# A change to a kernel

A Trainium2 kernel in raw Bass. Each change is traced through the code before it is run; then its result is given, and at the end why.

## The inputs

From the reference program:

~~~python
D_MODEL = 2048
BATCH = 1
SEQ = 256
DEPTH = 2
HEAD_DIM = 128
N_SLOTS = D_MODEL // HEAD_DIM
N_EVEN = (DEPTH + 1) // 2
N_ODD = DEPTH // 2
NSA_HEADS = 8
NSA_GROUPS = 2
NSA_HPG = NSA_HEADS // NSA_GROUPS
CMP_BLOCK = 32
CMP_STRIDE = 16
CMP_HIDDEN = 256
SEL_BLOCK = 64
SEL_TOP_N = 16
WINDOW = 512
MLA_HEADS = 8
MLA_Q_RANK = 512
MLA_KV_RANK = 256
MLA_NOPE = 128
MLA_ROPE = 64
MLA_V = 128
DSA_HEADS = 16
DSA_KV_HEADS = 4
IDX_HEADS = 16
IDX_DIM = 64
IDX_ROPE = 32
DSA_TOPK_MAX = 256
REL_BUCKETS = 32
REL_MAX_DIST = 128
FFN_HIDDEN = 4096
CONV_WIDTH = 3
ROPE_THETA = 10000.0
EPS = 1e-6
Q_BLOCK = 128
NEG = -1e30
FORCE = 1e9
EVEN_COLS = NSA_HEADS * HEAD_DIM + 6 * NSA_GROUPS * HEAD_DIM + 3 * NSA_HEADS + MLA_Q_RANK + MLA_KV_RANK + MLA_ROPE
EVEN_OUT = NSA_HEADS * HEAD_DIM + MLA_HEADS * MLA_V
ODD_COLS = DSA_HEADS * HEAD_DIM + 2 * DSA_KV_HEADS * HEAD_DIM + IDX_HEADS * IDX_DIM + IDX_DIM + IDX_HEADS
ODD_OUT = DSA_HEADS * HEAD_DIM
~~~

The reference program's inputs, by name, type and shape:

~~~text
x: float32 [1, 256, 2048]
c: float32 [1, 2048]
rel_bias: float32 [32, 16]
ada_w: float32 [2, 2, 2048, 6144]
ada_b: float32 [2, 2, 6144]
norm_g: float32 [2, 2, 2048]
ev_w_in: float32 [1, 2048, 3416]
ev_w_out: float32 [1, 2048, 2048]
nsa_qk_g: float32 [1, 2, 128]
cmp_pe: float32 [1, 2, 32, 128]
cmp_w1: float32 [1, 2, 4096, 256]
cmp_b1: float32 [1, 2, 256]
cmp_w2: float32 [1, 2, 256, 128]
cmp_b2: float32 [1, 2, 128]
mla_q_norm_g: float32 [1, 512]
mla_kv_norm_g: float32 [1, 256]
mla_w_uq: float32 [1, 512, 1536]
mla_w_ukv: float32 [1, 256, 2048]
mla_nope_g: float32 [1, 2, 128]
mla_rope_g: float32 [1, 2, 64]
od_w_in: float32 [1, 2048, 4176]
od_w_out: float32 [1, 2048, 2048]
dsa_qk_g: float32 [1, 2, 128]
ffn_w_up: float32 [2, 2048, 8192]
ffn_conv_w: float32 [2, 3, 8192]
ffn_conv_b: float32 [2, 8192]
ffn_w_down: float32 [2, 4096, 2048]
~~~

## The kernel

This version passes the check below. Parts that the changes do not touch are left out, as marked.

~~~python
import math
from contextlib import ExitStack, contextmanager
import numpy as np
import concourse.bass as bass
from concourse import mybir
F32 = mybir.dt.float32
F32R = mybir.dt.float32r
ALU = mybir.AluOpType
ACT = mybir.ActivationFunctionType
AX_X = mybir.AxisListType.X
P = 128
D = 2048
S = 256
ST = S // P
KT = D // P
HD = 128
# ... lines 17 to 23 stand in the diff
NCMP = S // CMP_STRIDE - 1
FFN = 4096
FT = FFN // P
# ... lines 27 to 39 left out
NB = 512
UK = 1
LATENT = E_COLS - E_GATE
EV_BLOCKS = ((E_KV, NB), (E_KV + NB, NB), (E_KV + 2 * NB, NB), (E_GATE, LATENT // 2), (E_GATE + LATENT // 2, LATENT // 2), (0, NB), (NB, NB))
# ... lines 44 to 48 left out
RING = 8
UNIT = UK * NB
ROWS = {}
# ... lines 52 to 101 left out
        self.handle, self.n = handle, 0
class Lane:
    def __init__(self, eng):
        self.eng, self.last = eng, None
    def done(self, ins, sig):
        ins.then_inc(sig.handle, 1)
        sig.n = sig.n + 1
        self.last = (sig, sig.n)
    def after(self):
        if self.last is not None:
            self.eng.wait_ge(self.last[0].handle, self.last[1])
    @contextmanager
    def loop(self, start, end, per, tail):
        base = {s: s.n for s in per}
        assert base[tail] > 0
        self.after()
        with self.eng.Fori(start, end) as i:
            for s, k in per.items():
                s.n = base[s] + (i - start) * k
            self.last = (tail, tail.n)
            yield i
        for s, k in per.items():
            s.n = base[s] + k * (end - start)
        self.last = (tail, tail.n)
# ... lines 126 to 128 left out
    at, native, plan, skipped = 0, 0, {}, {}
# ... lines 130 to 144 left out
def trunk_program(nc, x, c, rel_bias, ada_w, ada_b, norm_g, ev_w_in, ev_w_out, nsa_qk_g, cmp_pe, cmp_w1, cmp_b1,
# ... lines 146 to 148 left out
    PLAN, SKIPPED = weight_plan()
    MIX, MIX_LATE = even_middle()
    assert len(MIX + MIX_LATE) == PLAN["ev_out"] - PLAN["ev_mid"]
    def mix_end(*unit):
        return PLAN["ev_mid"] + (MIX + MIX_LATE).index(unit) + 1
    def nth(name, u, k):
        return UK * (PLAN[name] + u - SKIPPED[name]) + k + 1
    PAIRS_BEFORE = {(0, "in"): 0, (1, "in"): 8, (1, "out"): 16, (2, "in"): 32, (3, "in"): 40, (3, "out"): 48}
    GATE_SUMS = (0, 2, 3, 5, 6)
    ctx = ExitStack()
    with ctx:
        def sb(name, shape, dt=F32):
            return ctx.enter_context(nc.sbuf_tensor(name, shape, dt))
        def sem(name):
            return ctx.enter_context(nc.semaphore(name))
# ... lines 164 to 172 stand in the diff
        ring_hi = sb("ring_hi", [P, RING, UNIT], F32R)
        with nc.sbuf_tensor("ring", [P, RING, UNIT], F32) as ring:
            pass
        ring_lo = sb("ring_lo", [P, RING, UNIT], F32R)
        con = sb("con", [P, C_COLS])
        prm = sb("prm", [P, PRM])
        ropeg = sb("ropeg", [P, 2 * ROPE])
        ones = sb("ones", [P, P])
        cs = sb("cs", [P, KT])
        cs_now = sb("cs_now", [P, 6])
        cw_now = sb("cw_now", [P, 2, 4, 2, 4])
        modc = sb("modc", [P, 2, KT])
        xst = sb("xst", [P, 4, ST])
        st = sb("st", [P, 64])
        nmx = sb("nmx", [P, 3, 2])
        sm = sb("sm", [P, 3, 2])
        rw = sb("rw", [P, 3, 2])
        cbias = sb("cbias", [P, ST, NCMP, NSA_H])
        gs = sb("gs", [P, 3])
# ... lines 192 to 199 stand in the diff
            ("side", [P, 7168], F32),
            ("kT", [P, 4, S], F32), ("kpT", [ROPE, S], F32), ("qT", [P, 2, S], F32), ("knT", [P, S], F32),
            ("qpT", [ROPE, S], F32),
            ("L", [P, 4, 3 * P], F32),
            ("PT", [P, 2, 3 * P], F32))
        _, first_ring = layout(("below_first_ring", [P, NORMED + 7168], F32), ("first_ring", [P, 2, D], F32))
        _, hT_hi = layout(("below_hT_hi", [P, SPLIT], F32), ("hT_hi", [P, KT, S], F32R))
        actF, = layout(("actF", [P, FT * S], F32))
# ... lines 208 to 218 stand in the diff
        valid = con[:, C_VALID:C_VALID + ST]
        ev = wide[:, 0:ST * E_COLS].rearrange("p (t n) -> p t n", t=ST)
        od = wide[:, 0:ST * O_COLS].rearrange("p (t n) -> p t n", t=ST)
# ... lines 222 to 239 left out
        quarters = hT[:, 0:2, :]
# ... lines 241 to 245 left out
        isc = side[:, 1792:1792 + 384]
        iwk = side[:, 2176:2176 + 384]
        _, selm, ident_r = layout(("below_selm", [P, NORMED + 2560], F32), ("selm", [P, 3 * P], F32R),
# ... lines 249 to 259 stand in the diff
        x_in = sem("x_in")
        rows_in = sem("rows_in")
        c_in, buckets_in = sem("c_in"), sem("buckets_in")
        landed = [sem(f"landed{s}") for s in range(RING)]
# ... lines 264 to 266 left out
        unit_used = sig("unit_used")
        dve_s = sig("dve_s")
        ada_used = sig("ada_used")
        acc_clear = sig("acc_clear")
        sums_done, sums_row, cols_done = sig("sums_done"), sig("sums_row"), sig("cols_done")
        hi_ok, lo_ok = sig("hi_ok"), sig("lo_ok")
        h_hi, h_lo = sig("h_hi"), sig("h_lo")
        prm_T = sig("prm_T")
        prm_ok = sig("prm_ok")
        cs_ok, ones_ok = sig("cs_ok"), sig("ones_ok")
        modc_ok = sig("modc_ok")
        xsq, xsd, xn_ok, xn_act = sig("xsq"), sig("xsd"), sig("xn_ok"), sig("xn_act")
        xT = sig("xT")
        hT_act, hT_dve = sig("hT_act"), sig("hT_dve")
# ... lines 281 to 286 stand in the diff
        (ev_sq, ev_var, ev_nrm, gates_raw, gates_ok, ek_T, ek_ok, flat_ok, hid_ok, kc_T, kc_sq, kc_var, kc_ok, kcT_ok,
         vc_ok, mla_out, mla_sq, mla_var, mla_nrm) = (sig(n) for n in (
             "ev_sq", "ev_var", "ev_nrm", "gates_raw", "gates_ok", "ek_T", "ek_ok", "flat_ok", "hid_ok", "kc_T", "kc_sq",
             "kc_var", "kc_ok", "kcT_ok", "vc_ok", "mla_out", "mla_sq", "mla_var", "mla_nrm"))
        (od_sq, od_var, od_nrm, dk_T, dk_ok, irope, ik_T, ik_ok, iq_T, iq_ok, idx_mm, irel, isum) = (sig(n) for n in (
            "od_sq", "od_var", "od_nrm", "dk_T", "dk_ok", "irope", "ik_T", "ik_ok", "iq_T", "iq_ok", "idx_mm", "irel", "isum"))
        sel_ok, ident_ok = sig("sel_ok"), sig("ident_ok")
        quarter_ok, fold_mm = sig("quarter_ok"), sig("fold_mm")
        bias_mm, bias_ok = sig("bias_mm"), sig("bias_ok")
        block = ctx.enter_context(nc.Block())
        def wsrc(w, k0, kn, c0, n):
            return w[k0 * P:(k0 + kn) * P, c0:c0 + n] if isinstance(c0, int) else w[k0 * P:(k0 + kn) * P, bass.ds(c0, n)]
        n_params = [0]
        STAGE_IN = ("ev_in", "up0", "od_in", "up1")
        FIRST_MOD, DIRECT = 2 * KT, 4
# ... lines 302 to 304 left out
        MOD_PASS = ([], GATE4 + TWO, [], GATE4)
# ... lines 306 to 310 left out
            return FIRST_MOD + 3 * KT * n
        def first_used(n):
            return first_mod(n) - DIRECT
# ... lines 314 to 320 stand in the diff
            return aring[:, m % 2, :], ada_landed[m % 2], FIRST_MOD // 4 + (m - FIRST_MOD) // 2
        CLEARED = (2, 5, 8, 11, 12)
        EV_MEANS = ((0, 8), (8, 14), (16, 24), (24, 32))
        def gate_cols(n, j):
            if n == 1:
                return hT[:, 2 * j:2 * j + 2, :].rearrange("p k s -> p (k s)")
            return acc[:, 2, j * NB:(j + 1) * NB]
# ... lines 328 to 393 left out
        def _(sp):
# ... lines 395 to 415 left out
            for dst, src in ((con[:, :], k_con), (fold4, k_fold),
# ... lines 417 to 419 left out
                sp.dma_start(dst, src).then_inc(params_in, 16)
            sp.dma_start(x_sb[:, :, :], x.rearrange("o (t p) n -> p (o t) n", p=P)).then_inc(x_in, 16)
            def unit(idx, u, src, dst):
                if not (isinstance(idx, int) and idx < RING):
                    sp.wait_ge(unit_used.handle, idx - (RING - 1))
                sp.dma_start(dst, src).then_inc(landed[u % RING], 16)
            def matrix(first, w, units, c0, n, idx_extra=0):
                for u in range(units):
                    g = first + u
                    src = wsrc(w, u * UK, UK, c0, n).rearrange("(k p) n -> p k n", p=P)
                    dst = ring[:, g % RING, 0:UK * n].rearrange("p (k n) -> p k n", k=UK)
# ... lines 431 to 468 left out
            for b in range(4):
                sp.wait_ge(res_out.handle, 3 * 4 + b + 1)
                sp.dma_start(out.rearrange("o (t p) n -> p (o t) n", p=P)[:, :, b * NB:(b + 1) * NB],
                             x_sb[:, :, b * NB:(b + 1) * NB]).then_inc(out_stored, 16)
            sp.wait_ge(out_stored, 64)
        @block.gpsimd
        def _(pool):
# ... lines 476 to 484 left out
            def load(m, n, t, k, extra=0):
                slot, landed_, _ = mod_slot(m)
                slots = 4 if m < FIRST_MOD else 2
                if not (isinstance(extra, int) and m < slots):
                    pool.wait_ge(ada_used.handle, extra + (m - slots + 1) - (DIRECT if m >= FIRST_MOD else 0))
# ... lines 490 to 538 left out
        def pe_attention(pe, lane, att, product, in_front):
# ... lines 540 to 615 left out
            def values(n):
                kind, h = units[n]
                q = qh[n]
                first, last = n in att.first_of, n in att.last_of
# ... lines 620 to 662 left out
        def _(pe):
            lane = Lane(pe)
            def wait_unit(u, extra=0):
                pe.wait_ge(landed[u % RING], extra * (16 // RING) + 16 * (u // RING + 1))
# ... lines 667 to 679 left out
            def bias_bank(b):
                nc.tensor.matmul(ps[:, b, :].rearrange("p (s h) -> p s h", h=SLOTS), ident,
                                 causal[:, b * 32:(b + 1) * 32].unsqueeze(2).broadcast_to([P, 32, SLOTS]), start=True, stop=False,
                                 skip_group_check=True)
# ... lines 684 to 695 left out
            def column_sums(n):
                pe.wait_ge(ones_ok.handle, 1)
                for t in range(2):
                    pe.wait_ge(ada_used.handle, first_used(n) - 1 + t)
# ... lines 700 to 702 left out
                if n == 0:
                    pe.wait_ge(cs_ok.handle, 1)
                    for m in range(FIRST_MOD - DIRECT, FIRST_MOD):
# ... lines 706 to 708 left out
                        for j in range(4):
                            ins = nc.tensor.matmul(ps[32 * j:32 * j + 1, sums_bank(n) + t, :], cs[:, k:k + 1], slot[:, j * NB:(j + 1) * NB],
                                                   start=False, stop=k == KT - 1)
                lane.done(ins, sums_done)
            def column_turn(n):
                pe.wait_ge(sums_row.handle, n + 1)
                for t in range(2):
                    for j in range(4):
                        ins = nc.tensor.transpose(ps[:, sums_bank(n) + t, j * P:(j + 1) * P], mrow[:, t, j * P:(j + 1) * P], ident)
                lane.done(ins, cols_done)
            def normed(n, banks):
                for b in banks:
                    if n == 0:
                        pe.wait_ge(xn_ok.handle, 2 * (b // 2 + 1))
                    else:
                        pe.wait_ge(xn_ok.handle, 2 + 6 * n + (1, 2, 4, 6)[b // 2])
                        if b < 4:
# ... lines 726 to 732 stand in the diff
                        for t in range(ST):
                            ins = nc.tensor.transpose(ps[:, turn_bank(n, b), k * S + t * P:k * S + (t + 1) * P],
                                                      xn[:, t, (2 * b + k) * P:(2 * b + k + 1) * P], ident)
                    lane.done(ins, xT)
            def parts_of(hi, lo):
                return tuple((lambda k, t, x=x: x[:, k, t * P:(t + 1) * P]) for x in (hi, lo))
            def parts_of_heads(att):
                return (lambda k, t: head_hi(att, att.kt.index(k), t)), (lambda k, t: hT_lo[:, k, t * P:(t + 1) * P])
            h_parts, act_parts = parts_of(hT_hi, hT_lo), parts_of(act_hi, act_lo)
            def rows_block(name, first, units, n, bank, left, extra=0, pairs_before=None, part=None):
                for u in range(*(part or (0, units))):
                    g = PLAN[name] + first + u
                    if pairs_before is not None:
                        pe.wait_ge(h_lo.handle, pairs_before + u // 2 + 1)
                    w_hi, w_lo = (r[:, g % RING, 0:UK * n].rearrange("p (k n) -> p k n", k=UK)
                                  for r in (ring_hi, ring_lo))
                    for k in range(UK):
                        start, stop = u == 0 and k == 0, u == units - 1 and k == UK - 1
                        pe.wait_ge(hi_ok.handle, extra * UK + nth(name, first + u, k))
                        for t in range(ST):
                            o = ps[:, bank + t, 0:n]
                            hi, lo = (x(u * UK + k, t) for x in left)
                            nc.tensor.matmul(o, hi, w_hi[:, k, :], start=start, stop=False)
                            nc.tensor.matmul(o, lo, w_hi[:, k, :], start=False, stop=False)
                        pe.wait_ge(lo_ok.handle, extra * UK + nth(name, first + u, k))
# ... lines 758 to 760 left out
            def gate_rows(n, js=range(4)):
                pe.wait_ge(ada_used.handle, first_used(n) + GATE_UNITS[n])
# ... lines 763 to 773 left out
            def head_product(name, att, left):
                def product(q, b):
                    kt, at, start, stop = att.kt[q], 2 * q + b, q == 0, q == KT - 1
                    w_hi, w_lo = (x[:, (PLAN[name] + at) % RING, :] for x in (ring_hi, ring_lo))
                    pe.wait_ge(hi_ok.handle, nth(name, at, 0))
                    for t in range(ST):
                        hi, lo = (x(kt, t) for x in left)
                        nc.tensor.matmul(ps[:, 2 * b + t, :], hi, w_hi, start=start, stop=False)
                        nc.tensor.matmul(ps[:, 2 * b + t, :], lo, w_hi, start=False, stop=False)
                    pe.wait_ge(lo_ok.handle, nth(name, at, 0))
# ... lines 784 to 792 left out
            def heads_out(name, n, att):
# ... lines 794 to 804 left out
                rows_block(name, 3 * KT, KT, NB, 0, left, part=(7, 12))
                column_turn(n + 1)
                rows_block(name, 3 * KT, KT, NB, 0, left, part=(12, KT))
                keep_warm(n)
            def down(name, n):
                rows_block(name, 0, FT, NB, 0, act_parts, pairs_before=PAIRS_BEFORE[n, "out"])
                pe.wait_ge(up_pair.handle, 32 * (n // 2 + 1))
                gate_rows(n)
                rows_block(name, FT, FT, NB, 2, act_parts)
                for b in range(2):
                    pe.wait_ge(res_out.handle, 4 * n + 1 + b)
                    if b == 0 or n == 3:
                        rows_block(name, FT * (2 + b), FT, NB, 2 * b, act_parts)
                    else:
                        pe.wait_ge(gate_ok.handle, 4 * (n + 1))
                        column_sums(n + 1)
                        rows_block(name, FT * (2 + b), FT, NB, 2 * b, act_parts, part=(0, 6))
                        column_turn(n + 1)
                        rows_block(name, FT * (2 + b), FT, NB, 2 * b, act_parts, part=(6, FT))
# ... lines 824 to 855 stand in the diff
            def even_in():
                def beside(i):
                    if i == 30:
# ... lines 859 to 864 left out
                        lane.done(ins, ek_T)
                    if i == 76:
# ... lines 867 to 872 left out
                        lane.done(ins, ek_T)
# ... lines 874 to 890 left out
            def even_mixer():
# ... lines 892 to 903 left out
                def mix(units):
                    for kind, a, u in units:
# ... lines 906 to 922 left out
                        else:
                            w = ring[:, g % RING, :].rearrange("p (k n) -> p k n", k=UK)
                            first, tiles = (0, Q_RANK // P) if a < 3 else (12, KV_RANK // P)
                            for k in range(UK):
                                kt = u * UK + k
# ... lines 928 to 950 left out
            def odd_in():
# ... lines 952 to 964 left out
                def beside(i):
# ... lines 966 to 979 left out
                    if i == 112:
# ... lines 981 to 986 left out
                        lane.done(ins, dk_T)
                for part in ((0, 2), (2, 4), (4, KT)):
                    rows_block("od_in", 0, KT, NB, 0, h_parts, pairs_before=PAIRS_BEFORE[2, "in"], part=part)
                    if part[0] < 4:
                        normed(2, (6 + part[0] // 2,))
# ... lines 992 to 1003 left out
                heads_out("od_out", 2, ODA)
            for n in range(4):
                normed(n, range(3))
# ... lines 1007 to 1013 stand in the diff
                elif n == 2:
                    odd_in()
# ... lines 1016 to 1022 stand in the diff
            lane = Lane(act)
            def run(sig_, out_, in_, f, chain=False, **kw):
                if chain:
                    lane.after()
                ins = nc.scalar.activation(out_, in_, f, **kw)
                if sig_ is not None:
                    lane.done(ins, sig_)
            def x_squares(b, scratch=sgate, half=None):
                for t in range(ST):
# ... lines 1032 to 1035 left out
                    run(xsq, scratch[:, 0:2, :].rearrange("p b s -> p (b s)"), x_sb[:, t, b * NB:(b + 1) * NB], ACT.Square, chain=True,
                        scale=D ** -0.5, accum_out=xst[:, b, t:t + 1])
# ... lines 1038 to 1041 left out
            run(cs_ok, cs[:, :], cs[:, :], ACT.Silu)
            act.wait_ge(x_in, 16)
            for b in range(4):
                x_squares(b, hT)
            x_norm(0)
            act.wait_ge(xsd.handle, 2)
            for b in range(4):
                cols = slice(b * NB, (b + 1) * NB)
                for t in range(ST):
                    run(xn_ok, xn[:, t, cols], x_sb[:, t, cols], ACT.Copy, scale=xst[:, 0, t:t + 1])
            for i, b in enumerate(BIAS_BANKS):
                act.wait_ge(bias_mm.handle, i + 1)
                run(bias_ok, bias[:, :, b * 32:(b + 1) * 32], ps[:, b, :].rearrange("p (s h) -> p h s", h=SLOTS), ACT.Copy)
            def high(name, u, extra=0, w=UNIT):
                g = PLAN[name] + u
                act.wait_ge(landed[g % RING], extra * (16 // RING) + 16 * (g // RING + 1))
                for k in range(UK):
                    part = slice(k * w // UK, (k + 1) * w // UK)
                    run(hi_ok, ring_hi[:, g % RING, part], ring[:, g % RING, part], ACT.Copy)
            def highs(name, u0, u1, extra=0, w=UNIT):
                for u in range(u0, u1):
# ... lines 1063 to 1069 stand in the diff
                else:
                    x_squares(3, half=n)
                    x_norm(n)
                    act.wait_ge(xsd.handle, 2 * n + 2)
                    for b in range(2):
                        cols = slice(b * NB, (b + 1) * NB)
                        run(xn_act, xn[:, 1, cols], x_sb[:, 1, cols], ACT.Copy, scale=xst[:, 0, 1:2])
                act.wait_ge(modc_ok.handle, 2 * (n + 1))
                for b in range(8):
                    if b % 2 == 0:
                        act.wait_ge(xT.handle, 8 * n + b + 1)
                        for k in range(2):
                            kt = 2 * b + k
                            run(hT_act, hT[:, kt, :], ps[:, turn_bank(n, b), k * S:(k + 1) * S], ACT.Identity,
                                bias=modc[:, 0, kt:kt + 1], scale=modc[:, 1, kt:kt + 1])
                        act.wait_ge(hT_act.handle, hT_act.n)
                    else:
                        act.wait_ge(hT_dve.handle, 8 * n + b + 1)
                    run(h_hi, hT_hi[:, 2 * b:2 * b + 2, :], hT[:, 2 * b:2 * b + 2, :], ACT.Copy)
                    if b == 3 and n > 0:
                        highs(STAGE_IN[n], 4, AHEAD)
# ... lines 1091 to 1111 left out
            def down(name, n, next_name):
                units = FT
                for u in range(units // 2):
                    act.wait_ge(up_pair.handle, 32 * (n // 2) + turns_for(u))
                    run(h_hi, act_hi[:, 2 * u:2 * u + 2, :], act_pair(u), ACT.Copy)
# ... lines 1117 to 1123 stand in the diff
                    run(None, root[:, :], ones[:, 0:1], ACT.Sqrt)
                highs(name, units + AHEAD, units + AHEAD + 10)
                for b in range(3):
# ... lines 1127 to 1137 left out
            def squares(sig_, col, src, width):
                run(sig_, scr[:, 0:width], src, ACT.Square, chain=True, scale=width ** -0.5, accum_out=st[:, col:col + 1])
            def attention(att, name, in_front):
# ... lines 1141 to 1157 left out
                def exps(n):
                    kind, h = units[n]
                    act.wait_ge(att.l_ok.handle, n + 1)
                    for t, off, nk in ((1, 0, S), (0, S, P)):
                        if kind == "cmp":
                            off, nk = t * NCMP, NCMP
                        run(att.p_ok if t == 0 else None, L[:, n % 4, off:off + nk], L[:, n % 4, off:off + nk], ACT.Exp, scale=-1.0,
                            bias=nmx[:, n % 3, t:t + 1], accum_out=sm[:, n % 3, t:t + 1])
# ... lines 1166 to 1174 left out
                def rounded(n):
                    q = head_at(att, n, LAG + 2)
                    if q is not None:
                        act.wait_ge(att.o_ok.handle, n - LAG - 1)
                        raw = hT[:, att.kt[q], :]
# ... lines 1180 to 1195 left out
            def even_in():
                def blk(j):
                    c0, n = EV_BLOCKS[j]
                    act.wait_ge(unit_used.handle, PLAN["ev_in"] + KT * (j + 1))
                    for t in range(ST):
                        run(proj_out if t == 1 else None, ev[:, t, c0:c0 + n], ps[:, 2 * (j % 2) + t, 0:n], ACT.Copy)
                def head_squares(c0, heads, col):
                    for t in range(ST):
                        lane.after()
                        for h in range(heads):
                            run(ev_sq, side[:, 3584 + h * HD:3584 + (h + 1) * HD], ev[:, t, c0 + h * HD:c0 + (h + 1) * HD], ACT.Square,
                                scale=HD ** -0.5, accum_out=st[:, col + heads * t + h:col + heads * t + h + 1])
# ... lines 1208 to 1235 left out
            def even_mixer():
# ... lines 1237 to 1250 left out
                def hidden(a):
                    act.wait_ge(fold_mm.handle, a + 1)
                    for hc in range(2):
                        col = ROWS["b1"][0] + 2 * a + hc
                        run(hid_ok, hid[:, a, hc, :], ps[:, 7, (2 * a + hc) * 32:(2 * a + hc) * 32 + NSA_G * NCMP], ACT.Gelu_apprx_tanh,
                            bias=prm[:, col:col + 1])
                def quarter(a):
                    act.wait_ge(unit_used.handle, mix_end("cmp", a, 15))
                    run(quarter_ok, quarters[:, a, :], ps[:, 4 + a, 0:CMP_HID], ACT.Copy)
                def mla_evict(b):
                    act.wait_ge(unit_used.handle, mix_end("mla", b, 3 if b < 3 else 1))
# ... lines 1262 to 1306 left out
            def odd_in():
                def blk(j):
                    c0, n = OD_BLOCKS[j]
                    act.wait_ge(unit_used.handle, PLAN["od_in"] + KT * (j + 1))
                    for t in range(ST):
                        run(proj_out if t == 1 else None, od[:, t, c0:c0 + n], ps[:, 2 * (j % 2) + t, 0:n], ACT.Copy)
                    if j in OD_NORMED:
                        lane.after()
                        for t in range(ST):
                            for h in range(4):
                                col = 8 * OD_NORMED.index(j) + 4 * t + h
                                run(od_sq, squared[:, 4 * t + h, :], od[:, t, c0 + h * HD:c0 + (h + 1) * HD], ACT.Square,
                                    scale=HD ** -0.5, accum_out=st[:, col:col + 1])
# ... lines 1320 to 1333 left out
                for i in range(AHEAD, len(OD_BLOCKS) * KT):
                    high("od_in", i, w=UK * OD_BLOCKS[i // KT][1])
                    if i == 30:
                        run(ident_ok, ident_r[:, :], ident, ACT.Copy)
                    p, at = divmod(i - 65, 3)
                    if at == 0 and 0 <= p <= IDX_H // 2:
                        if p == 0:
                            act.wait_ge(ik_T.handle, 1)
                            run(ik_ok, ikT, ps[:, 6, 0:S], ACT.Copy)
# ... lines 1343 to 1351 left out
                    if i == 118:
                        act.wait_ge(dk_T.handle, 1)
                        for j in range(DSA_KV):
                            run(dk_ok, dsa_kT[:, :, j * HD:(j + 1) * HD],
                                ps[:, 4 + j // 2, (j % 2) * S:(j % 2 + 1) * S].rearrange("p (t s) -> p t s", t=ST), ACT.Copy,
# ... lines 1357 to 1386 stand in the diff
                act.wait_ge(unit_used.handle, PLAN[name] + 16 * KT)
            highs("ev_in", 0, AHEAD)
            for n in range(4):
                normed(n)
# ... lines 1391 to 1398 left out
                else:
                    up(f"up{n // 2}", n // 2)
                    down(f"down{n // 2}", n, "od_in" if n == 1 else None)
        @block.vector
        def _(dve):
            lane = Lane(dve)
            v = nc.vector
            def put(ins, sig_=None):
                lane.done(ins, sig_ if sig_ is not None else dve_s)
            def mod_unit(m, t, col, extra=0):
                slot, landed_, before = mod_slot(m)
                dve.wait_ge(landed_, extra * (4 if m < FIRST_MOD else 8) + 16 * (before + 1))
# ... lines 1411 to 1441 left out
            def loop_unit(n, j, i):
                t, _, k = MOD_PASS[n][j]
# ... lines 1444 to 1460 left out
            def normed(n):
                if n == 0:
                    squares_sum(n)
                dve.wait_ge(xsq.handle, 9 * n + 8)
                lane.after()
                put(v.tensor_tensor(xst[:, 0, :], xst[:, 0, :], xst[:, 3, :], ALU.add), xsd)
                dve.wait_ge(xsq.handle, 9 * n + 9)
                put(v.reciprocal(xst[:, 0, :], xst[:, 0, :]), xsd)
                if n == 0:
                    return
                lane.after()
                for b in range(4):
                    for t in range(ST if b >= 2 else 1):
                        cols = slice(b * NB, (b + 1) * NB)
                        put(v.tensor_scalar(xn[:, t, cols], x_sb[:, t, cols], xst[:, 0, t:t + 1], None, ALU.mult), xn_ok)
            def low(name, u, extra=0, w=UNIT):
                g = (PLAN[name] + u) % RING
                for k in range(UK):
                    part = slice(k * w // UK, (k + 1) * w // UK)
                    dve.wait_ge(hi_ok.handle, extra * UK + nth(name, u, k))
# ... lines 1481 to 1490 left out
            def columns(n):
                dve.wait_ge(cols_done.handle, n + 1)
                shift, scale = (ps[:, sums_bank(n) + t, :].rearrange("p (b g r) -> p g b r", b=4, g=4)[:, :, :, 0] for t in range(2))
# ... lines 1494 to 1497 left out
            def modulate(n):
# ... lines 1499 to 1501 left out
                before = PAIRS_BEFORE[n, "in"]
                for b in range(1, 8, 2):
                    dve.wait_ge(xT.handle, 8 * n + b + 1)
                    for k in range(2):
                        kt = 2 * b + k
# ... lines 1507 to 1516 left out
            def residual(name, n, units, b):
# ... lines 1518 to 1520 left out
                dve.wait_ge(unit_used.handle, PLAN[name] + units * (2 if heads and b == 0 else b + 1))
# ... lines 1522 to 1548 left out
            def down(name, n, next_name):
                before, units = PAIRS_BEFORE[n, "out"], FT
                for u in range(units // 2):
                    low_pair(before + u, act_lo[:, 2 * u:2 * u + 2, :], act_pair(u), act_hi[:, 2 * u:2 * u + 2, :])
# ... lines 1553 to 1560 stand in the diff
                def more(u0, u1):
                    for u in range(u0, u1):
                        low(name, u)
# ... lines 1564 to 1643 left out
            def even_in():
                H2 = ROPE // 2
                def flat_keys():
                    dve.wait_ge(ek_T.handle, 1)
                    for a in range(2):
                        for g in range(NSA_G):
                            for hh in range(2):
                                src = ps[:, 6 + a, g * S + 16 * hh:g * S + 16 * hh + 240].rearrange("p (j l) -> p j l", l=16)
                                dst = flat[:, a, 16 * hh:16 * hh + 16, g * NCMP:(g + 1) * NCMP].rearrange("p l j -> p j l")
# ... lines 1653 to 1748 left out
            def odd_in():
# ... lines 1750 to 1804 left out
                for i in range(AHEAD, len(OD_BLOCKS) * KT):
# ... lines 1806 to 1824 left out
                    if i == 109:
                        lane.after()
                        put(v.tensor_scalar(selm[:, :], iwk, TAKEN / 2, NEG, ALU.is_gt, ALU.mult), sel_ok)
                    if i >= 74 and (i - 74) % KT == 0:
                        mean_squares(OD_NORMED[(i - 74) // KT])
                    if i >= 80 and (i - 80) % KT == 0:
                        scale_block(OD_NORMED[(i - 80) // KT])
# ... lines 1832 to 1851 stand in the diff
                cw4 = prm[:, CW_COL + f * 6 * FT:CW_COL + (f + 1) * 6 * FT].rearrange("p (j g t) -> p j g t", j=3, g=2)
                cb3 = prm[:, CB_COL + f * 2 * FT:CB_COL + (f + 1) * 2 * FT].rearrange("p (g t) -> p g t", g=2)
                sums_cleared(n)
                def four(i, step, at):
                    return slice(at, at + 4) if isinstance(i, int) else bass.ds(i * step + at, 4)
                def one_pass(i):
                    loop_cs(n, i)
                    j = 0
                    for s in range(2):
                        first = isinstance(i, int) and s == 0
                        put(v.tensor_copy(cw_now[:, s, 0:3, :, :], cw4[:, :, :, four(i, 8, 4 * s)]), cw_ok)
                        put(v.tensor_copy(cw_now[:, s, 3, :, :], cb3[:, :, four(i, 8, 4 * s)]), cw_ok)
# ... lines 1864 to 1878 stand in the diff
            lows("ev_in", 0, AHEAD)
            for n in range(4):
                if n > 0:
                    normed(n)
# ... lines 1883 to 1891 left out
                else:
                    up(f"up{n // 2}", n // 2)
# ... lines 1894 to 1907 left out
~~~

## The check

Each version is built for the chip and then run in the instruction-level simulator with its race detector on. The run must end, and the outputs must be finite and agree with the reference within bounds. A version can fail by a data race, a semaphore race, a deadlock, NaN or inf, wrong values, a read of memory that it has not written, or a refusal by the build. The simulator fills memory that was never written with NaN and refuses most reads of bytes that still belong to an earlier tile. The race detector takes semaphore waits and drains, with what follows from them, as order. Queue order serves between TensorE's matmuls and transposes, except in the row-tile case below; on another engine it does not order a compute instruction's write after an earlier compute instruction's read, whatever the distance. It also counts as data races, when nothing orders them, two engines on one PSUM bank and 32-partition quadrant, reads included; two matmuls from different row tiles of one tiling mode into one bank and quadrant; and two Pool instructions in which different Q7 cores both read or both write the same 16 partitions, the cores being counted from each operand's start partition. A wait on an engine's compute instruction covers its earlier compute instructions. Most reads of SBUF or PSUM bytes last written under another tensor's name are refused, padding included.

## Change 1, to the kernel above

~~~diff
--- before.py
+++ after.py
@@ -17,7 +17,7 @@
 NSA_H, NSA_G, MLA_H, DSA_H, DSA_KV = 8, 2, 8, 16, 4
 Q_RANK, KV_RANK, ROPE = 512, 256, 64
 IDX_H, IDX_D, IDX_ROPE = 16, 64, 32
-BANK_TURNS = (0, 2, 1, 3)
+TILE_AT = (4, 7, 10, 13)
 BIAS_BANKS = (4, 5, 6, 7, 2, 0, 1, 3)
 TOPK = min(256, S // 4)
 CMP_BLOCK, CMP_STRIDE, CMP_HID = 32, 16, 256
@@ -164,9 +164,6 @@
         def sig(name):
             return Signal(sem(name))
         x_sb = sb("x_sb", [P, ST, D])
-        with nc.sbuf_tensor("hT", [P, KT, S], F32) as hT:
-            pass
-        hT_lo = sb("hT_lo", [P, KT, S], F32R)
         bias = sb("bias", [P, SLOTS, S])
         acc = sb("acc", [P, 3, D])
         aring = sb("aring", [P, 2, D])
@@ -192,8 +189,17 @@
         root = sb("root", [P, 1])
         NORMED = ST * O_COLS
         SPLIT = NORMED + ST * D
+        APART = KT * S + SPLIT
+        SPAN = APART + KT * S
+        with nc.sbuf_tensor("hT", [P, KT, S], F32) as hT:
+            pass
+        with nc.sbuf_tensor("hT_span", [P, SPAN], F32R) as hT_span:
+            pass
+        with nc.sbuf_tensor("hT_lo", [P, KT, S], F32R) as hT_lo:
+            pass
         def layout(*tensors):
             with ExitStack() as region:
+                region.enter_context(nc.sbuf_tensor("below_" + tensors[0][0] + "_lo", [P, KT * S], F32))
                 return [region.enter_context(nc.sbuf_tensor(*t)) for t in tensors]
         wide, side, kT, kpT, qT, knT, qpT, L, PT = layout(
             ("wide", [P, NORMED], F32),
@@ -208,11 +214,11 @@
         wide_r, side_r = layout(("wide_r", [P, NORMED], F32R), ("side_r", [P, 7168], F32R))
         act_lo, _, act_hi = layout(("act_lo", [P, FT, S], F32R), ("below_act_hi", [P, NORMED - FT * S], F32),
                                    ("act_hi", [P, FT, S], F32R))
-        _, cbuf, sgate, rtmp, mrow = layout(("below_cbuf", [P, SPLIT + KT * S], F32),
+        _, cbuf, sgate, rtmp = layout(("below_cbuf", [P, SPLIT + KT * S], F32),
                                       ("cbuf", [P, 2, 2, S], F32),
-                                      ("sgate", [P, 2, S], F32),
-                                      ("rtmp", [P, 2, NB], F32),
-                                      ("mrow", [P, 2, NB], F32))
+                                      ("sgate", [P, 4, S], F32),
+                                      ("rtmp", [P, 2, NB], F32))
+        mrow = cbuf[:, :, :, :].rearrange("p b g s -> p b (g s)")
         ps = ctx.enter_context(nc.psum_tensor("ps", [P, 8, 512], F32))
         ident = con[:, C_ID:C_ID + P]
         causal = con[:, C_CAUSAL:C_CAUSAL + S]
@@ -249,11 +255,13 @@
                                   ("ident_r", [P, P], F32R))
         m8 = side[:, 3072:3088].rearrange("p (t n) -> p t n", t=ST)
         scr = side[:, 3072:7168]
+        def hT_halves(kt):
+            return bass.AP(tensor=hT_span, offset=kt * S, ap=[[SPAN, P], [APART, 2], [1, S]])
         msq = PT[:, :, :].rearrange("p b (k n) -> p (b k) n", k=3)
         def act_pair(u):
             return actF[:, 2 * u * S:(2 * u + 2) * S].rearrange("p (f s) -> p f s", f=2)
         def turns_for(u):
-            return 4 * (u // 2) + 3 + u % 2
+            return 4 * (u // 2) + 2 + 2 * (u % 2)
         squared = cbuf[:, :, :, :].rearrange("p b g (k n) -> p (b g k) n", k=2)
         mean_q, mean_k = (st[:, 0:48].rearrange("p (t n) -> p t n", t=ST)[:, :, c0:c1] for c0, c1 in ((0, 16), (16, 24)))
         params_in = sem("params_in")
@@ -281,6 +289,7 @@
         proj_out = sig("proj_out")
         gate_red, gate_ok = sig("gate_red"), sig("gate_ok")
         res_out, res_half = sig("res_out"), sig("res_half")
+        up_cross, up_raw = sig("up_cross"), sig("up_raw")
         up_conv, up_silu, up_pair = sig("up_conv"), sig("up_silu"), sig("up_pair")
         cw_ok, gconv = sig("cw_ok"), sig("gconv")
         tbl_clear, cb_mm, cb_ok = sig("tbl_clear"), sig("cb_mm"), sig("cb_ok")
@@ -314,7 +323,7 @@
         def sums_bank(n):
             return 2 if n == 0 else 6
         def turn_bank(n, b):
-            return 4 + b % 4 if n == 0 else (4, 5, 6, 7, 2, 3, 4, 5)[b]
+            return 4 + b % 4 if n != 2 else (4, 5, 6, 7, 2, 3, 4, 5)[b]
         def mod_slot(m):
             if m < FIRST_MOD:
                 return (aring[:, m % 4, :] if m % 4 < 2 else first_ring[:, m % 4 - 2, :]), ada_landed[m % 4], m // 4
@@ -726,7 +735,7 @@
                             pe.wait_ge(xn_act.handle, 2 * (n - 1) + b // 2 + 1)
                     if b == (3 if n == 0 else 2):
                         pe.wait_ge(modc_ok.handle, 2 * (n + 1))
-                    again = 4 if n == 0 else 6
+                    again = 6 if n == 2 else 4
                     if b >= again:
                         pe.wait_ge((hT_act if b % 2 == 0 else hT_dve).handle, 8 * n + 2 * ((b - again) // 2 + 1))
                     for k in range(2):
@@ -824,32 +833,27 @@
                         keep_warm(n)
             def up(name, f):
                 def one_pass(i):
-                    for s in range(2):
-                        if f > 0 or not isinstance(i, int):
-                            pe.wait_ge(up_pair.handle, i * 8 + (32 * f + 4 * s - 4))
-                        for gv in range(2):
-                            for u in range(KT):
-                                at = 2 * KT * s + KT * gv + u
-                                g = PLAN[name] + at
-                                if isinstance(i, int) and at in (2, 4):
-                                    normed(2 * f + 1, (5 + at // 2,))
-                                if isinstance(i, int) and at < KT:
-                                    pe.wait_ge(h_lo.handle, PAIRS_BEFORE[2 * f + 1, "in"] + u // 2 + 1)
-                                w_hi, w_lo = (r[:, g % RING, :].rearrange("p (k n) -> p k n", k=UK) for r in (ring_hi, ring_lo))
-                                for k in range(UK):
-                                    kt = u * UK + k
-                                    o = [ps[:, 4 * s + 2 * gv + q // 2, (q % 2) * S:(q % 2 + 1) * S] for q in range(4)]
-                                    pe.wait_ge(hi_ok.handle, i * (4 * KT) + nth(name, at, k))
-                                    for q in range(4):
-                                        hi = w_hi[:, k, q * P:(q + 1) * P]
-                                        start = u == 0 and k == 0 and q % 2 == 0
-                                        nc.tensor.matmul(o[q], hi, hT_hi[:, kt, :], start=start, stop=False, skip_group_check=True)
-                                        nc.tensor.matmul(o[q], hi, hT_lo[:, kt, :], start=False, stop=False, skip_group_check=True)
-                                    pe.wait_ge(lo_ok.handle, i * (4 * KT) + nth(name, at, k))
-                                    for q in range(4):
-                                        ins = nc.tensor.matmul(o[q], w_lo[:, k, q * P:(q + 1) * P], hT_hi[:, kt, :], start=False,
-                                                               stop=u == KT - 1, skip_group_check=True)
-                                lane.done(ins, unit_used)
+                    for ph in range(4):
+                        gv = ph % 2
+                        for u in range(KT):
+                            at = KT * ph + u
+                            g = PLAN[name] + at
+                            if isinstance(i, int) and at in (1, 2, 4, 6):
+                                normed(2 * f + 1, (4 + (1, 2, 4, 6).index(at),))
+                            if isinstance(i, int) and at < KT:
+                                pe.wait_ge(h_lo.handle, PAIRS_BEFORE[2 * f + 1, "in"] + u // 2 + 1)
+                            w_hi, w_lo = (r[:, g % RING, :] for r in (ring_hi, ring_lo))
+                            pe.wait_ge(hi_ok.handle, i * (4 * KT) + nth(name, at, 0))
+                            for q in range(4):
+                                if u == 0 and (f > 0 or ph >= 2 or not isinstance(i, int)):
+                                    pe.wait_ge(up_raw.handle, i * 16 + (64 * f + 4 * (ph - 2) + q + 1))
+                                nc.tensor.matmul(ps[:, 4 * gv + q, :].rearrange("p (h s) -> p h s", h=2), w_hi[:, q * P:(q + 1) * P], hT_halves(u),
+                                                 start=u == 0, stop=False, skip_group_check=True)
+                            pe.wait_ge(lo_ok.handle, i * (4 * KT) + nth(name, at, 0))
+                            for q in range(4):
+                                ins = nc.tensor.matmul(ps[:, 4 * gv + q, S:2 * S], w_lo[:, q * P:(q + 1) * P], hT_hi[:, u, :],
+                                                       start=False, stop=u == KT - 1, skip_group_check=True)
+                            lane.done(ins, unit_used)
                 one_pass(0)
                 with lane.loop(1, 4, {unit_used: 4 * KT}, unit_used) as i:
                     one_pass(i)
@@ -1007,7 +1011,7 @@
                 if n == 0:
                     column_sums(n)
                     column_turn(n)
-                normed(n, range(3, 8 if n == 0 else 6))
+                normed(n, range(3, (8, 4, 6, 4)[n]))
                 if n == 0:
                     even_in()
                     even_mixer()
@@ -1016,7 +1020,7 @@
                     odd_mixer()
                 else:
                     up(f"up{n // 2}", n // 2)
-                    pe.wait_ge(up_pair.handle, 32 * (n // 2) + 28)
+                    pe.wait_ge(up_raw.handle, 64 * (n // 2) + 60)
                     down(f"down{n // 2}", n)
         @block.scalar
         def _(act):
@@ -1063,7 +1067,7 @@
                     high(name, u, extra, w)
             def sums_copy(n):
                 act.wait_ge(sums_done.handle, n + 1)
-                run(sums_row, mrow[:, :, :], ps[:, sums_bank(n):sums_bank(n) + 2, :], ACT.Copy)
+                run(sums_row, mrow, ps[:, sums_bank(n):sums_bank(n) + 2, :], ACT.Copy)
             def normed(n):
                 if n == 0:
                     sums_copy(n)
@@ -1117,7 +1121,9 @@
                     if 2 * u >= AHEAD:
                         highs(name, 2 * u, 2 * u + 2)
                     if u % 2 == 1 and u < 8:
-                        up_tile(n // 2, 28 + u // 2, u // 2, 1)
+                        up_copy(n // 2, 4, 0, u // 2)
+                    if u in (2, 4, 6, 8):
+                        up_center(n // 2, 4, 0, u // 2 - 1)
                 highs(name, units, units + AHEAD)
                 gate_copies(n, 1)
                 if n < 3:
@@ -1357,30 +1363,40 @@
                                 scale=prm[:, ROWS["dsa_g"][0] + 1:ROWS["dsa_g"][0] + 2])
                 run(None, root[:, :], ones[:, 0:1], ACT.Exp)
                 blk(len(OD_BLOCKS) - 1)
-            def up_tile(f, before, r, s, extra=0):
-                q, b = BANK_TURNS[r], r % 2
-                if not (isinstance(extra, int) and f == 0 and before < 2):
-                    act.wait_ge(up_pair.handle, extra + (32 * f + before - 1))
-                for gv in range(2):
-                    run(up_conv if gv == 1 else None, cbuf[:, b, gv, :],
-                        ps[:, 4 * s + 2 * gv + q // 2, (q % 2) * S:(q % 2 + 1) * S], ACT.Identity,
-                        bias=cw_now[:, s, 3, gv, q:q + 1], scale=cw_now[:, s, 2, gv, q:q + 1])
-                act.wait_ge(gconv.handle, extra + (32 * f + before + 1))
-                run(up_silu, sgate[:, b, :], cbuf[:, b, 0, :], ACT.Silu)
+            def up_copy(f, i, ph, r):
+                gv, s = (ph - 1) % 2, (ph - 1) // 2
+                at = 4 * s + r
+                act.wait_ge(unit_used.handle, i * (4 * KT) + (PLAN[f"up{f}"] + KT * ph))
+                if gv == 1 and r >= 2:
+                    act.wait_ge(up_pair.handle, i * 8 + (32 * f + at - 1))
+                if gv == 0 and r < 2 and (f > 0 or s > 0 or not isinstance(i, int)):
+                    act.wait_ge(up_pair.handle, i * 8 + (32 * f + at - 1))
+                run(up_cross, cbuf[:, r % 2, 1, :], ps[:, 4 * gv + r, S:2 * S], ACT.Copy)
+            def up_center(f, i, ph, r):
+                gv, s, b = (ph - 1) % 2, (ph - 1) // 2, r % 2
+                act.wait_ge(up_raw.handle, i * 16 + (64 * f + 4 * (ph - 1) + r + 1))
+                run(up_conv, cbuf[:, b, 0, :], cbuf[:, b, 1, :], ACT.Identity,
+                    bias=cw_now[:, s % 2, 3, gv, r:r + 1], scale=cw_now[:, s % 2, 2, gv, r:r + 1])
+            def up_gate(f, i, ph, r):
+                act.wait_ge(gconv.handle, i * 8 + (32 * f + 4 * ((ph - 1) // 2) + r + 1))
+                run(up_silu, sgate[:, r, :], cbuf[:, r % 2, 0, :], ACT.Silu)
             def up(name, f):
                 def one_pass(i):
-                    for s in range(2):
-                        first = isinstance(i, int) and s == 0
-                        for u in range(2 * KT):
+                    for ph in range(4):
+                        first = isinstance(i, int) and ph == 0
+                        for u in range(KT):
                             if not (first and u < AHEAD):
-                                high(name, 2 * KT * s + u, i * (4 * KT))
-                            if not first and u % 8 == 5:
-                                if u == 5:
-                                    act.wait_ge(cw_ok.handle, i * 4 + (16 * f + 2 * s))
-                                    act.wait_ge(unit_used.handle, i * (4 * KT) + (PLAN[name] + 2 * KT * s))
-                                up_tile(f, 4 * s - 4 + u // 8, u // 8, 1 - s, i * 8)
+                                high(name, KT * ph + u, i * (4 * KT))
+                            if not first and u in TILE_AT:
+                                if u == TILE_AT[0]:
+                                    act.wait_ge(cw_ok.handle, i * 4 + (16 * f + 2 * ((ph - 1) // 2 + 1)))
+                                up_copy(f, i, ph, TILE_AT.index(u))
+                            if not first and u - 1 in TILE_AT:
+                                up_center(f, i, ph, TILE_AT.index(u - 1))
+                            if not first and u - 2 in TILE_AT and ph % 2 == 1:
+                                up_gate(f, i, ph, TILE_AT.index(u - 2))
                 one_pass(0)
-                with lane.loop(1, 4, {hi_ok: 4 * KT * UK, up_conv: 8, up_silu: 8}, hi_ok) as i:
+                with lane.loop(1, 4, {hi_ok: 4 * KT * UK, up_cross: 16, up_conv: 16, up_silu: 8}, hi_ok) as i:
                     one_pass(i)
                 highs(f"down{f}", 0, AHEAD)
                 act.wait_ge(cw_ok.handle, 16 * (f + 1))
@@ -1553,8 +1569,10 @@
                     if 2 * u >= AHEAD:
                         lows(name, 2 * u, 2 * u + 2)
                     if u % 2 == 1 and u < 8:
-                        q = BANK_TURNS[u // 2]
-                        up_tile(n // 2, 28 + u // 2, u // 2, 1, actF[:, (28 + q) * S:(29 + q) * S])
+                        up_sum(n // 2, 4, 0, u // 2)
+                    if u in (2, 4, 6, 8):
+                        r = u // 2 - 1
+                        up_taps(n // 2, 4, 0, r, actF[:, (28 + r) * S:(29 + r) * S])
                     if n == 1 and u in (9, 11, 13, 15):
                         rest_unit(n)
                 late = len(MOD_REST[n]) - rest_at[n] + (EARLY_GATE if n == 1 else 0)
@@ -1832,20 +1850,23 @@
                     if i in OD_ADA:
                         rest_unit(2)
                 scale_block(OD_NORMED[-1])
-            def up_tile(f, before, r, s, dst, extra=0):
-                q, b = BANK_TURNS[r], r % 2
-                dve.wait_ge(up_conv.handle, extra + (32 * f + before + 1))
-                for gv in range(2):
-                    for tap in range(2):
-                        d = tap + 1
-                        u = ps[:, 4 * s + 2 * gv + q // 2, (q % 2) * S:(q % 2 + 1) * S - d]
-                        cb = cbuf[:, b, gv, d:S]
-                        lane.after()
-                        put(v.scalar_tensor_tensor(cb, u, cw_now[:, s, 1 - tap, gv, q:q + 1], cb, ALU.mult, ALU.add),
-                            gconv if (gv == 0 and tap == 1) else None)
-                dve.wait_ge(up_silu.handle, extra + (32 * f + before + 1))
-                lane.after()
-                put(v.tensor_tensor(dst, sgate[:, b, :], cbuf[:, b, 1, :], ALU.mult), up_pair)
+            def up_sum(f, i, ph, r):
+                dve.wait_ge(up_cross.handle, i * 16 + (64 * f + 4 * (ph - 1) + r + 1))
+                raw = cbuf[:, r % 2, 1, :]
+                put(v.tensor_tensor(raw, ps[:, 4 * ((ph - 1) % 2) + r, 0:S], raw, ALU.add), up_raw)
+            def up_taps(f, i, ph, r, dst):
+                gv, s, b = (ph - 1) % 2, (ph - 1) // 2, r % 2
+                dve.wait_ge(up_conv.handle, i * 16 + (64 * f + 4 * (ph - 1) + r + 1))
+                for tap in range(2):
+                    d = tap + 1
+                    cb = cbuf[:, b, 0, d:S]
+                    lane.after()
+                    put(v.scalar_tensor_tensor(cb, cbuf[:, b, 1, 0:S - d], cw_now[:, s % 2, 1 - tap, gv, r:r + 1], cb, ALU.mult, ALU.add),
+                        gconv if gv == 0 and tap == 1 else None)
+                if gv == 1:
+                    dve.wait_ge(up_silu.handle, i * 8 + (32 * f + 4 * s + r + 1))
+                    lane.after()
+                    put(v.tensor_tensor(dst, sgate[:, r, :], cbuf[:, b, 0, :], ALU.mult), up_pair)
             def up(name, f):
                 n = 2 * f + 1
                 per = len(MOD_PASS[n])
@@ -1864,15 +1885,20 @@
                         for u in range(2 * KT):
                             if not (first and u < AHEAD):
                                 low(name, 2 * KT * s + u, i * (4 * KT))
-                            if not first and u % 8 == 5:
-                                at = 4 * s - 4 + BANK_TURNS[u // 8]
-                                dst = actF[:, at * S:(at + 1) * S] if isinstance(i, int) else actF[:, bass.ds(i * (8 * S) + at * S, S)]
-                                up_tile(f, 4 * s - 4 + u // 8, u // 8, 1 - s, dst, i * 8)
+                            ph, w = 2 * s + u // KT, u % KT
+                            if not (isinstance(i, int) and ph == 0):
+                                if w in TILE_AT:
+                                    up_sum(f, i, ph, TILE_AT.index(w))
+                                if w - 1 in TILE_AT:
+                                    r = TILE_AT.index(w - 1)
+                                    at = 4 * ((ph - 1) // 2) + r
+                                    dst = actF[:, at * S:(at + 1) * S] if isinstance(i, int) else actF[:, bass.ds(i * (8 * S) + at * S, S)]
+                                    up_taps(f, i, ph, r, dst)
                             if u % 8 == 1 and due(u // 8, 4, per // 2):
                                 loop_unit(n, j, i)
                                 j += 1
                 one_pass(0)
-                with lane.loop(1, 4, {dve_s: (2 if n < 3 else 1) + 8 * 3, cw_ok: 4, gconv: 8, up_pair: 8, lo_ok: 4 * KT * UK, ada_used: per}, lo_ok) as i:
+                with lane.loop(1, 4, {dve_s: (2 if n < 3 else 1) + 8 * 3, cw_ok: 4, gconv: 8, up_raw: 16, up_pair: 8, lo_ok: 4 * KT * UK, ada_used: per}, lo_ok) as i:
                     one_pass(i)
                 lows(f"down{f}", 0, AHEAD)
             first_sums()
~~~

### Trace

1. Hunks in order.
- `BANK_TURNS` becomes `TILE_AT = (4, 7, 10, 13)`.
- `hT` and `hT_lo` leave the persistent list. `hT`, `hT_span` ([P, SPAN], F32R) and `hT_lo` are opened and freed at the region base, and `layout` puts a 4096-column pad first.
- `sgate` grows to 4 slots, and `mrow` becomes a view of `cbuf`.
- `hT_halves` is a hand-built AP on `hT_span`. `turns_for` changes. New signals are `up_cross` and `up_raw`.
- `turn_bank`, `again` and the `normed` ranges change for n = 1, 3.
- PE `up` has four phases, banks `4*gv+q`, and reads `hT_halves(u)`.
- ACT: `up_copy`, `up_center`, `up_gate`. DVE: `up_sum`, `up_taps`. The tails sit in `down`, and the loop counts change.

2. Addresses. With KT*S = 4096 elements, `hT`, `hT_span` and `hT_lo` all start at base B, because each is freed at once. `hT_hi` comes from `layout`: pad 4096, then `below_hT_hi` SPLIT, so it sits at B + 4096 + SPLIT = B + APART. `hT_halves(kt)` reads offset kt*256, then kt*256 + APART. Half 0 is therefore the bytes of `hT_lo[:, kt, :]` and half 1 the bytes of `hT_hi[:, kt, :]`. The last element for kt = 15 is 3840 + APART + 255 = SPAN − 1, inside the row. Dim 0 steps SPAN, one row, as the Trainium skill (SBUF — State Buffer) requires; later dims step along the partition. APART must fit the 16-bit step. From the constants ODD_COLS = 2048 + 1024 + 1024 + 64 + 16 = 4176, so NORMED = 8352, SPLIT = 12448 and APART = 16544, below 32768. The definition of `O_COLS` is left out; that value assumes it equals ODD_COLS.

3. Space. The old `hT_lo` took 16 KiB persistently, and the new pad takes 16 KiB in every layout. The `cbuf` layout had 1024 + 512 + 1024 + 1024 = 3584 columns and now has 1024 + 1024 + 1024 = 3072. The footprint does not grow.

4. Matmul shape and flags. The output `ps[:, 4*gv+q, :]` is 2×256 = 512 fp32, one bank, and the moving operand is 512 columns. `start=u == 0` clears that bank once per phase. Columns 0:S collect hi·lo, and columns S:2S collect hi·hi plus `w_lo`·`hT_hi`. `up_sum` adds 0:S to the copied S:2S, giving the same three terms as before.

5. Who writes the bytes under the name `hT_span`? The diff uses the name only in its allocation, SPAN and `hT_halves`. No instruction writes through it. Half 1 is last written by `run(h_hi, hT_hi[:, 2 * b:2 * b + 2, :], hT[...], ACT.Copy)`, under `hT_hi`. Half 0 is last written under `hT` by `run(hT_act, hT[:, kt, :], ...)`, or under `hT_lo` by DVE; the body of `low_pair` is left out, but the diff does not touch it, and `hT_span` did not exist before. The check refuses most reads of bytes last written under another tensor's name. The first such read is the matmul at f = 0, i = 0, ph = 0, u = 0, q = 0. It reads `hT_span` offsets 0..255 and APART..APART+255, none written under that name. This is refused on every schedule.

6. Anything earlier than that matmul? Stage 0 uses `mrow`, now inside `cbuf`. `sums_copy` writes it and signals `sums_row`, and `column_turn` waits `sums_row >= n + 1`, all under `cbuf`. `squared`, also in `cbuf`, is used in `odd_in` (n = 2), later. For n = 0, `turn_bank` and `again` keep their values. For n = 1, `normed(1, range(3, 4))` uses banks 4..7 for b = 0..3. Banks 6 and 7 are `sums_bank(1)`, and b = 2 waits `modc_ok >= 4` before bank 6; the increments of `modc_ok` in `columns` are left out. b = 3 follows b = 2 in PE order.

7. Transposes inside `up`. At = 1, 2, 4, 6 run b = 4..7 into banks 4..7, while phase 0 accumulates in banks 0..3. b = 4 waits `hT_act >= 8 + 2`, met after ACT's b = 0 evacuation of bank 4. b = 5 waits `hT_dve >= 10` for bank 5. Unit u needs `h_lo` pair u//2 + 1. Pair 4 (b = 4) is first needed at u = 8, after at = 1, so no cycle forms. The old code also began its first up phase in bank 0 at u = 0, behind the `h_lo` wait for pair 1. Phase 1 reaches banks 4..7 after the `h_lo` wait for pair 8 at u = 14, which follows the evacuations.

8. Bank reuse. At ph = 2, i = 0, q: `up_raw >= q + 1`, given by `up_sum` for phase 0's tile q during ph = 1. At i = 1, ph = 0: 16 − 8 + q + 1 = 9 + q, the sums of phase 2 (counts 9..12), whose bank is q. At i = 3, ph = 3: 48 + 4 + q + 1, phase 13's sums. `up_sum` waits `up_cross`, so ACT's read of the bank precedes DVE's. `down` waits `up_raw >= 60`, the sums of phase 14 in banks 0..3, before writing bank 0.

9. Possible deadlock. PE at ph = 2, u = 0 needs `up_raw` 4, issued by DVE at ph = 1, w = 13, before PE needs unit 32. ACT's `up_copy` at ph = 1, u = 4 waits `unit_used >= PLAN + 16`; ACT has rounded units through 20, so PE can finish unit 15. No cycle arises.

10. `cbuf` reuse. At ph = 1 (gv = 0), r = 2, `up_copy` overwrites `cbuf[:, 0, 1, :]` with no `up_pair` wait. The earlier readers are `up_center` r = 0 on ACT and DVE's taps. `up_gate` r = 0 at u = 6 waits `gconv >= 1`, which covers the taps and, through `up_conv`, the centre. `up_center` r = 2 overwrites `cbuf[:, 0, 0, :]`, which `up_gate` r = 0 read on ACT. It waits `up_raw` 3, from `up_sum` r = 2, which waited `up_cross` 3, an ACT instruction later than that gate; the wait covers earlier ones. At ph = 2 (gv = 1), r = 0 overwrites slot 0 after `up_gate` r = 2's `gconv` wait. r ≥ 2 waits `up_pair >= at − 1`, the r − 2 product. For ph = 3, s = 1, r = 0: `up_pair >= 3`, the r = 2 product on slot 0.

11. Counts. Per trip DVE puts 16 taps pairs = 32, of which 8 go to `gconv`, leaving 24 = 8*3 on `dve_s`. `up_cross`, `up_conv` and `up_raw` are 16 each. `turns_for(14)` = 30 and `turns_for(15)` = 32 match tiles 28, 29 and 30, 31 in order r. In the tail, (i = 4, ph = 0) gives gv = 1, s = −1, s % 2 = 1; `up_cross` 64 − 4 + r + 1 matches.

12. Weighing. The synchronisation in steps 6 to 11 closes on printed waits. The fault of step 5 is certain: the first matmul through `hT_halves(0)` reads bytes last written as `hT_hi` and `hT_lo`/`hT`, under a name nothing writes. A build refusal of the hand-built F32R operand would come first, but steps 2 and 4 found its row step, size and bounds legal. The forecast is a refused read at the first up-projection matmul.

Verdict before the run: it reads memory that it has not written, or goes out of bounds (chance of passing: 12 in 100).

### Result

The version read memory that it had not written, or went out of bounds.

~~~text
RuntimeError: Attempt to read data for sbuf tensor hT_span (id: 30) accessed memory that's potentially conflicting with
  - hT_lo (line 198, 
~~~

## Trying a fix

Step 5 found this fault. The reading tensor `hT_span` (id 30) is what `hT_halves` addresses, and `hT_lo` on line 198 is the writer's name that the cut message still shows. Both halves need writes under the name through which they are read.

~~~diff
--- before.py
+++ after.py
@@ -196,6 +196,5 @@
         with nc.sbuf_tensor("hT_span", [P, SPAN], F32R) as hT_span:
             pass
-        with nc.sbuf_tensor("hT_lo", [P, KT, S], F32R) as hT_lo:
-            pass
+        hT_lo, hT_hi = (hT_span[:, at:at + KT * S].rearrange("p (k s) -> p k s", k=KT) for at in (0, APART))
         def layout(*tensors):
             with ExitStack() as region:
@@ -210,5 +209,4 @@
             ("PT", [P, 2, 3 * P], F32))
         _, first_ring = layout(("below_first_ring", [P, NORMED + 7168], F32), ("first_ring", [P, 2, D], F32))
-        _, hT_hi = layout(("below_hT_hi", [P, SPLIT], F32), ("hT_hi", [P, KT, S], F32R))
         actF, = layout(("actF", [P, FT * S], F32))
         wide_r, side_r = layout(("wide_r", [P, NORMED], F32R), ("side_r", [P, 7168], F32R))
~~~

As views of `hT_span`, `hT_lo` and `hT_hi` keep addresses, shape and F32R, and their writes carry the name that the matmul reads. No space or count changes. The risk is the gap between the halves: it holds `actF` and other names, so a check over the whole extent of the access would still refuse. A left-out use needing a handle, or a race in the new up-projection, could also show. The odds are about even. Chance of passing: 57 in 100.

The patched version passed the check.

The run confirms that the shared name removes the refusal, that reads across the gap pass and that no second fault shows; it was a simulator run, with nothing run on a chip. Addresses, instructions and waits stay as they were, so the patch only quiets the check while the program does the same as before. It adds no order and gives up nothing. That no left-out use of `hT_lo` or `hT_hi` needs a tensor handle is known only from the pass.

## Why change 1 failed

The deciding rule is the check's own: most reads of bytes last written under another tensor's name are refused, a matmul operand's here, even at equal addresses. Before the change, each matmul took `hT_hi[:, kt, :]` or `hT_lo[:, kt, :]` by its writer's own name, which protected these lines. By the code, only the checker objects: the offsets coincide with the written bytes, and the `h_lo` wait precedes the read.

The trace in hindsight. The forecast was right, and step 5 decided it; the message names `hT_lo`, one of the two names that step 5 left open for half 0, and is cut there, so it does not show whether other names followed. It also shows that the build accepted the hand-built operand. Step 6 is false in one detail: `normed(1, range(3, 4))` transposes only b = 3, into bank 7; b = 0 to 2 come from the earlier `normed(n, range(3))`. Step 1 is false in one detail too: `hT` was already opened and freed at once before the change, and only `hT_lo` was persistent. In step 7 the pair of b = 4 is pair 5 by that step's own count, u//2 + 1. Steps 2 (`O_COLS`), 5 (`low_pair`), 6 (`modc_ok`) and 7 (the evacuations by DVE and the increments of `h_lo`) rested on left-out lines, so step 12 says too much where it has the synchronisation close on printed waits. The patched version differs only in the names, so its pass settles the synchronisation of steps 6 to 11 for the simulator.

To carry over. When a change reads bytes through a tensor that overlays others, by a slice or by a hand-built AP, check under which tensor name each byte it reads was last written; for most reads matching addresses do not satisfy the check, and the last write and the read must go through the same tensor.
